# A change to a kernel

A Trainium2 kernel in Tile. Each change is traced through the code before it is run; then its result is given, and at the end why.

## The inputs

From the reference program:

~~~python
D_MODEL = 1024
BATCH = 1
SEQ = 1024
DEPTH = 1
CHUNK = 64
HEAD_SIZE = 64
D_RWKV = D_MODEL
N_RWKV_HEADS = D_RWKV // HEAD_SIZE
D_CONV = D_MODEL
CONV_WIDTH = 31
D_DECAY_LORA = 64
D_AAA_LORA = 64
D_GATE_LORA = 128
D_FF = 4 * D_MODEL
N_BRANCHES = 2
RMS_EPS = 1e-6
LN_EPS = 1e-5
GN_EPS = 64e-5
DECAY_OFFSET = 0.5
COL_RKV = 3 * D_RWKV
COL_GLU = 2 * D_CONV
COL_GATE = N_BRANCHES * D_MODEL
IN_COLS = COL_RKV + COL_GLU + COL_GATE
kernel_name = "hybrid_rwkv7_conformer_gated_block"
_drawn_inputs = setup_inputs
def setup_inputs(seed: int = 0) -> dict:
    key = jax.random.key(seed)
    ks = iter(jax.random.split(key, 40))
    L = DEPTH
    f32 = jnp.float32
    def nrm(shape, scale):
        return jax.random.normal(next(ks), shape, f32) * scale
    def unif(shape, lo, hi):
        return jax.random.uniform(next(ks), shape, f32, minval=lo, maxval=hi)
    return {
        "x": nrm((BATCH, SEQ, D_MODEL), 1.0),
        "norm_mix_g": 1.0 + nrm((L, D_MODEL), 0.05),
        "w_in": nrm((L, D_MODEL, IN_COLS), D_MODEL ** -0.5),
        "b_gate": nrm((L, COL_GATE), 0.1),
        "mu_rkv": unif((L, COL_RKV), 0.0, 1.0),
        "mu_lora": unif((L, 3, D_MODEL), 0.0, 1.0),
        "decay_w0": unif((L, D_RWKV), -3.0, 2.0),
        "decay_w1": nrm((L, D_MODEL, D_DECAY_LORA), D_MODEL ** -0.5),
        "decay_w2": nrm((L, D_DECAY_LORA, D_RWKV), 0.1),
        "aaa_a0": nrm((L, D_RWKV), 0.1),
        "aaa_a1": nrm((L, D_MODEL, D_AAA_LORA), D_MODEL ** -0.5),
        "aaa_a2": nrm((L, D_AAA_LORA, D_RWKV), 0.5 * D_AAA_LORA ** -0.5),
        "gate_g1": nrm((L, D_MODEL, D_GATE_LORA), D_MODEL ** -0.5),
        "gate_g2": nrm((L, D_GATE_LORA, D_RWKV), D_GATE_LORA ** -0.5),
        "k_k": 0.85 + nrm((L, D_RWKV), 0.05),
        "k_a": 1.0 + nrm((L, D_RWKV), 0.05),
        "r_k": nrm((L, N_RWKV_HEADS, HEAD_SIZE), 0.1),
        "ln_x_g": 1.0 + nrm((L, D_RWKV), 0.05),
        "ln_x_b": nrm((L, D_RWKV), 0.02),
        "w_rwkv_proj": nrm((L, D_RWKV, D_MODEL), D_RWKV ** -0.5),
        "conv_w": nrm((L, CONV_WIDTH, D_CONV), CONV_WIDTH ** -0.5),
        "conv_b": nrm((L, D_CONV), 0.02),
        "conv_ln_g": 1.0 + nrm((L, D_CONV), 0.05),
        "conv_ln_b": nrm((L, D_CONV), 0.02),
        "w_conv_proj": nrm((L, D_CONV, D_MODEL), D_CONV ** -0.5),
        "w_out": nrm((L, D_MODEL, D_MODEL), D_MODEL ** -0.5),
        "norm_ff_g": 1.0 + nrm((L, D_MODEL), 0.05),
        "w_ff1": nrm((L, D_MODEL, D_FF), D_MODEL ** -0.5),
        "w_ff2": nrm((L, D_FF, D_MODEL), 0.5 * D_FF ** -0.5),
        "norm_final_g": 1.0 + nrm((D_MODEL,), 0.05),
    }
def setup_inputs(seed=0):
    import zlib
    import numpy as np
    out = dict(_drawn_inputs(seed))
    spreads = {}
    factors = {'b_gate': 3.61,
     'aaa_a0': 4.065,
     'k_k': 46.693,
     'k_a': 3.643,
     'ln_x_g': 4.235,
     'ln_x_b': 8.0,
     'conv_b': 4.549,
     'conv_ln_g': 3.055,
     'conv_ln_b': 8.0,
     'norm_ff_g': 3.24}
    for name, (base, spread) in spreads.items():
        noise = np.random.default_rng([zlib.crc32(name.encode()), seed]).standard_normal(out[name].shape)
        drawn = base * np.exp(spread * noise) if base else spread * noise
        out[name] = __import__('jax').numpy.asarray(drawn.astype(out[name].dtype))
    for name, factor in factors.items():
        out[name] = (out[name] * factor).astype(out[name].dtype)
    return out
~~~

## The kernel

This version passes the check below. Parts that the changes do not touch are left out, as marked.

~~~python
import math
from contextlib import ExitStack
import numpy as np
import concourse.bass as bass
import concourse.tile as tile
from concourse import mybir
from concourse._compat import with_exitstack
F32 = mybir.dt.float32
F32R = mybir.dt.float32r
AF = mybir.ActivationFunctionType
ALU = mybir.AluOpType
PSUM = bass.MemoryType.PSUM
DRAM = bass.MemoryType.DRAM
P = 128
T = 1024
NK = 8
SEG = 512
NSEG = 2
NCH = 8
CW = 31
TICK = 1800.0
GAP = 2000.0
DSHARE = 0.8
# ... lines 24 to 30 left out
RMS_EPS = 1e-6
LN_EPS = 1e-5
GN_EPS = 64e-5
VEC_NAMES = [
    "gmix", "bga", "bgc", "mur", "muk", "muv", "ml0", "ml1", "ml2", "w0", "a0", "kk", "ka",
    "rk", "lxg", "lxb", "cb", "clg", "clb", "nff", "nfin",
]
VOFF = {n: 8 * i for i, n in enumerate(VEC_NAMES)}
# ... lines 39 to 61 left out
def tile_hybrid_block(ctx: ExitStack, tc: tile.TileContext, xT, win, wap, wcp, wop, wf1, wf2,
                      vec, convw, wa1, g1, w2a2, g2, consts, eye16, out, dbg=None):
    nc = tc.nc
    class Ordered:
        def __init__(self, engine, price, on):
# ... lines 67 to 69 left out
            self.last = None
            self.work = 0.0
        def __getattr__(self, name):
            f = getattr(self.engine, name)
            def issue(*a, **k):
                ins = f(*a, **k)
                self.work += self.price(*a, **k)
                if self.on:
                    if self.last is not None:
                        tc.add_manual_dep(ins.ins, self.last.name, mybir.DependencyInfo(
                            mybir.DependencyClass.NoSync, mybir.DependencyReason.DATA), reason="order")
                    self.last = ins.ins
                else:
                    self.last = None
# ... lines 84 to 99 left out
    cp = ctx.enter_context(tc.tile_pool(name="cp", bufs=1))
    big = ctx.enter_context(tc.tile_pool(name="big", bufs=2))
    wp = ctx.enter_context(tc.tile_pool(name="wp", bufs=2))
    gp = ctx.enter_context(tc.tile_pool(name="gp", bufs=3, space=PSUM))
    lp = ctx.enter_context(tc.tile_pool(name="lp", bufs=1, space=PSUM))
    mp = ctx.enter_context(tc.tile_pool(name="mp", bufs=2, space=PSUM))
    chp = ctx.enter_context(tc.tile_pool(name="chp", bufs=1, space=PSUM))
    op = ctx.enter_context(tc.tile_pool(name="op", bufs=1, space=PSUM))
    dr = ctx.enter_context(tc.tile_pool(name="dr", bufs=1, space=DRAM))
    def dtile(name, shape):
        return dr.tile(shape, F32, tag=name, name=name)
    a_d = [dtile(f"a_d{i}", [P, T]) for i in range(NK)]
    c_d = [dtile(f"c_d{i}", [P, T]) for i in range(NK)]
    ga_d = [dtile(f"ga_d{i}", [P, T]) for i in range(NK)]
    gc_d = [dtile(f"gc_d{i}", [P, T]) for i in range(NK)]
    y_d = [dtile(f"y_d{i}", [P, T]) for i in range(NK)]
    z_d = [dtile(f"z_d{i}", [P, T]) for i in range(NK)]
    al_d = [dtile(f"al_d{i}", [P, T]) for i in range(NK)]
    bn_d = [dtile(f"bn_d{i}", [P, T]) for i in range(NK)]
    tg_d = dtile("tg_d", [P, T])
# ... lines 120 to 123 left out
    cst = cp.tile([P, NCONST], F32, tag="cst", name="cst")
    vt = cp.tile([P, NVEC], F32, tag="vt", name="vt")
    cw = cp.tile([P, NK, CW], F32, tag="cw", name="cw")
    nps = ExitStack()
    np_ = nps.enter_context(tc.tile_pool(name="np", bufs=1))
    xt = np_.tile([P, NK, T], F32, tag="xt", name="xt")
    for kt in range(NK):
        sync.dma_start(xt[:, kt, 0:SEG], xT[kt * P : (kt + 1) * P, 0:SEG])
    sync.dma_start(cst, consts[:, 0:NCONST])
    bones = np_.tile([P, P], F32, tag="bones", name="bones")
    sync.dma_start(bones, consts[:, C_BO : C_BO + P])
    sync.dma_start(vt, vec)
    for kt in range(NK):
        sync.dma_start(xt[:, kt, SEG:T], xT[kt * P : (kt + 1) * P, SEG:T])
    sync.dma_start(cw, convw)
    gm = cst[:, C_GM : C_GM + 128].rearrange("p (a t) -> p a t", a=2)
# ... lines 140 to 146 stand in the diff
    act.activation(bonr, bones, AF.Copy)
    sm = np_.tile([P, SEG], F32, tag="sm", name="sm")
    sync.dma_start(sm, consts[:, C_SM : C_SM + SEG])
    scanmask = cp.tile([P, SEG], mybir.dt.bfloat16, tag="scanmask", name="scanmask")
    act.activation(scanmask, sm, AF.Copy)
    def v(n, i):
        return vt[:, VOFF[n] + i : VOFF[n] + i + 1]
    drv = {}
    def derive(name, src, n, s1, s2):
        t = cp.tile([P, n], F32, tag=name, name=name)
        dve.tensor_scalar(out=t, in0=vt[:, VOFF[src] : VOFF[src] + n], scalar1=s1, scalar2=s2,
                          op0=ALU.mult, op1=ALU.add)
        drv[name] = t
    derive("omu", "mur", 24, -1.0, 1.0)
    derive("oml", "ml0", 24, -1.0, 1.0)
    derive("hbg", "bga", 16, 0.5, 0.0)
# ... lines 163 to 166 left out
    derive("hclg", "clg", 8, 0.5, 0.0)
    derive("hclb", "clb", 8, 0.5, 0.0)
    dve.tensor_scalar(out=cw, in0=cw, scalar1=0.5, scalar2=None, op0=ALU.mult)
    derive("ncb", "cb", 8, -1.0, 0.0)
    cws = cp.tile([P, NK, 16], F32, tag="cws", name="cws")
    cwe = cw[:, :, 0:30].rearrange("p k (a two) -> p k a two", two=2)
    dve.tensor_copy(cws[:, :, 0:1], cw[:, :, 0:1])
    dve.tensor_tensor(out=cws[:, :, 1:16], in0=cwe[:, :, :, 1], in1=cw[:, :, 2:31:2], op=ALU.add)
    def dv(n, i):
        return drv[n][:, i : i + 1]
    def gev(name):
        return wp.tile([P, SEG], F32, tag="gev", name=name)
    nload = [0]
    def load_weight(src):
        raw = wp.tile([P, 4, P], F32, tag="raw", name="raw")
        sync.dma_start(raw, src)
        def halve():
            hi = wp.tile([P, 4, P], F32R, tag="whi", name="whi")
            lo = wp.tile([P, 4, P], F32R, tag="wlo", name="wlo")
            act.activation(hi, raw, AF.Copy)
            eng = pool if nload[0] % 2 else dve
            nload[0] += 1
            eng.tensor_tensor(out=lo, in0=raw, in1=hi.bitcast(F32), op=ALU.subtract)
            return hi, lo
        return halve
    def split(hi, lo, src, eng=None):
        act.activation(hi, src, AF.Copy)
        (eng or dve).tensor_tensor(out=lo, in0=src, in1=hi.bitcast(F32), op=ALU.subtract)
    WAIT = "wait"
    def stream(pick):
        after = []
        def halves():
            while True:
                u = pick()
                if u is None:
                    return
# ... lines 203 to 209 stand in the diff
        def follow():
            todo = after[:]
            after.clear()
            for f in todo:
                g = f()
                if g is not None:
                    after.append(g)
        ahead = halves()
        q = []
        def fetch():
            while len(q) < 2 and not (q and q[-1][0] is WAIT):
                e = next(ahead, None)
                if e is None:
# ... lines 223 to 230 stand in the diff
            if not q:
                break
            if q[0][0] is WAIT:
                q.pop(0)
                follow()
                yield False
                continue
# ... lines 238 to 245 stand in the diff
            whi, wlo = w
            _, rhs, evac, segs = u
            if kh == 0:
                ps = {s: gp.tile([P, SEG], F32, tag="g", name="g") for s in segs}
            n = 0
            for s in segs:
                for k4 in range(4):
                    kt = 4 * kh + k4
                    rh, rl = rhs(kt, s)
                    pe.matmul(ps[s], whi[:, k4, :], rh, start=(kt == 0), stop=False)
                    pe.matmul(ps[s], whi[:, k4, :], rl, start=False, stop=False)
                    pe.matmul(ps[s], wlo[:, k4, :], rh, start=False, stop=(kt == 7))
                    follow()
                    if n == 1:
                        halve_next()
                    n += 1
                    if kt == 7:
                        after.append(lambda evac=evac, s=s, p=ps[s]: evac(s, p))
                    yield True
        while after:
            follow()
    def run(units):
        todo = list(units)
        for _ in stream(lambda: todo.pop(0) if todo else None):
            pass
    def gemm(wsrc, rhs, evac, segs=(0, 1)):
        run([(wsrc, rhs, evac, segs)])
    def wview(w, m):
        return w[m].rearrange("p (k c) -> p k c", c=P)
    def rms_scale(acc, eps):
# ... lines 276 to 288 stand in the diff
        pool.memset(zc, 0.0)
# ... lines 290 to 296 stand in the diff
                sq = np_.tile([P, SEG], F32, tag="sq", name="sq", bufs=3)
                if kt == 0:
                    act.activation(acc, xt[:, kt, sl], AF.Square)
# ... lines 300 to 317 stand in the diff
        tp = st.enter_context(tc.tile_pool(name="tp", bufs=5))
        rp = st.enter_context(tc.tile_pool(name="rp", bufs=3))
        qp = st.enter_context(tc.tile_pool(name="qp", bufs=4))
        def t2k(name):
            return tp.tile([P, SEG], F32, tag="t2k", name=name)
        def lps():
            return lp.tile([P, SEG], F32, tag="l", name="l")
# ... lines 325 to 359 stand in the diff
            sw, sa = zt("sav", "sw"), zt("sav", "sa")
            r1w, r1a = zt("stv", "r1w"), zt("stv", "r1a")
            r2, xw = zt("bkt", "r2"), zt("bkt", "xw", F32)
            for tgt, src, hi, lo in ((sw, w2a2[0:64], H0, H1), (sa, w2a2[64:128], H1, H0)):
                for i in range(NSEG):
                    cs = slice(i * SEG, (i + 1) * SEG)
                    raw = qp.tile([P, SEG], F32, tag="pl", name="zraw")
                    sync.dma_start(raw[H0], src[:, cs])
                    sync.dma_start(raw[H1], src[:, cs])
                    full = qp.tile([P, SEG], F32R, tag="mr", name="zfull")
                    act.activation(full[lo], raw[lo], AF.Copy)
                    act.activation(tgt[i][hi], raw[hi], AF.Copy)
                    dve.tensor_tensor(out=tgt[i][lo], in0=raw[lo], in1=full.bitcast(F32)[lo], op=ALU.subtract)
            def ev(s, ps):
                act.activation(xw[s][H0], ps[H0], AF.Tanh)
                act.activation(xw[s][H1], ps[H1], AF.Copy)
                for r1, own, other in ((r1w, H0, H1), (r1a, H1, H0)):
                    act.activation(r1[s][own], xw[s][own], AF.Copy)
                    act.activation(r1[s][other], xw[s][own], AF.Copy)
                    dve.tensor_tensor(out=r2[s][own], in0=xw[s][own], in1=r1[s].bitcast(F32)[own],
                                      op=ALU.subtract)
            yield from lora1(wa1, [(0, 0), (1, 64)], 64, ev)
            ZA.append((sw, sa, r1w, r1a, r2))
        ZA = []
        def second_layer(_):
            sw, sa, r1w, r1a, r2 = ZA[0]
            for p in range(NK):
                i, cs = p // 4, slice((p % 4) * P, (p % 4 + 1) * P)
                for s in range(NSEG):
                    sl = slice(s * SEG, (s + 1) * SEG)
                    pss = []
                    for wt_, r1, own in ((sw, r1w, H0), (sa, r1a, H1)):
# ... lines 392 to 394 left out
                        pss.append(ps)
                    yield
                    for ps, nm, dst in zip(pss, ("hw0", "ha0"), (z_d, al_d)):
                        t = qp.tile([P, SEG], F32, tag="pr", name="za")
                        act.activation(t, ps, AF.Tanh, bias=dv(nm, p), scale=0.5)
                        if dst is z_d:
                            dve.tensor_scalar(out=t, in0=t, scalar1=0.5, scalar2=0.5, op0=ALU.mult, op1=ALU.add)
                        sync.dma_start(dst[p][:, sl], t)
        def gate_lora():
            def ev(s, ps):
                t = gev("xg")
                act.activation(t, ps, AF.Tanh, scale=0.5)
                dve.tensor_scalar(out=t, in0=t, scalar1=0.5, scalar2=0.5, op0=ALU.mult, op1=ALU.add)
# ... lines 408 to 410 left out
        def u_rkv(p, which):
            base = "rkv".index(which)
            last = sp.tile([P, 1], F32, tag="last", name="last", bufs=2)
            def evac(s, ps):
                sh = sp.tile([P, SEG + 1], F32, tag="sh", name="sh")
                if s == 0:
                    dve.memset(sh[:, 0:1], 0.0)
                else:
                    dve.tensor_copy(sh[:, 0:1], last)
                act.activation(sh[:, 1 : SEG + 1], ps, AF.Copy, scale=v("mur", 8 * base + p))
                def rest():
                    t = rp.tile([P, SEG], F32, tag=which, name=which)
                    dve.scalar_tensor_tensor(out=t, in0=ps, scalar=dv("omu", 8 * base + p),
                                             in1=sh[:, 0:SEG], op0=ALU.mult, op1=ALU.add)
                    if s == 0:
                        dve.tensor_copy(last, sh[:, SEG : SEG + 1])
                    RKV[which, NSEG * p + s] = t
                return lambda: rest
            return (wview(win, 8 * base + p), hrhs, evac, (0, 1))
        D = {}
        def parts(src):
            hi = sp.tile([P, SEG], F32R, tag="hsh", name="hsh", bufs=2)
            act.activation(hi, src, AF.Copy)
            lo = sp.tile([P, SEG], F32R, tag="hsl", name="hsl", bufs=2)
            return src, hi, lo
        def parts_lo(src, hi, lo, eng=None):
            (eng or dve).tensor_tensor(out=lo, in0=src, in1=hi.bitcast(F32), op=ALU.subtract)
# ... lines 438 to 442 left out
        def prep(i):
            p, s = divmod(i, NSEG)
            sl = slice(s * SEG, (s + 1) * SEG)
# ... lines 446 to 451 left out
            sq = t2k("sq")
            act.activation(sq, k, AF.Square, scale=v("kk", p))
            yield
            hs = parts(sq)
# ... lines 456 to 460 left out
            dve.tensor_tensor_scan(out=cum, data0=scanmask, data1=sg, initial=0.0,
                                   op0=ALU.mult, op1=ALU.add)
            yield
            act.activation(wt[:, :, 1:65], ch(cum), AF.Exp, scale=-KAPPA)
# ... lines 465 to 663 left out
        def chain(i):
# ... lines 665 to 669 left out
            for c in range(NCH):
# ... lines 671 to 676 left out
                rs = sp.tile([P, 64], F32, tag="rsb", name="rsb", bufs=2)
# ... lines 678 to 681 left out
                last = s == NSEG - 1 and c == NCH - 1
                if not last:
                    stw = sp.tile([P, 64], F32, tag="stw", name="stw", bufs=2)
                    for h in range(2):
                        act.activation(stw[hr[h]], Q["stv"][hr[h], h, j, :], AF.Copy,
                                       scale=wc[hr[h], c, 0:1])
# ... lines 688 to 693 left out
                if not last:
# ... lines 695 to 702 left out
                    for h in range(2):
                        dve.scalar_tensor_tensor(out=nstv[hr[h], h, nj, :], in0=ps3[hr[h]],
                                                 scalar=wc[hr[h], c, 0:1], in1=stw[hr[h]],
                                                 op0=ALU.mult, op1=ALU.add)
# ... lines 707 to 709 left out
                if c == NCH - 1:
                    o = E["o"] = sp.tile([P, SEG], F32, tag="gno", name="o")
                    act.activation(o, po.rearrange("p c t -> p (c t)"), AF.Copy)
                yield
        def group_norm(i):
            p, s = divmod(i, NSEG)
            sl = slice(s * SEG, (s + 1) * SEG)
# ... lines 717 to 723 left out
            dve.scalar_tensor_tensor(out=o, in0=ps, scalar=-1.0 / 64, in1=o, op0=ALU.mult, op1=ALU.add)
            yield
            sq = sp.tile([P, SEG], F32, tag="gns", name="gsq")
            act.activation(sq, o, AF.Square)
            hs = parts(sq)
# ... lines 729 to 734 left out
            act.activation(sq, ps, AF.Ln, scale=1.0 / 64, bias=bias[:, 0:1])
            yield
            yield
            act.activation(sq, sq, AF.Exp, scale=-0.5)
            for _ in range(3):
                yield
            dve.tensor_tensor(out=o, in0=o, in1=sq, op=ALU.mult)
# ... lines 742 to 747 left out
            dve.scalar_tensor_tensor(out=o, in0=o, scalar=v("lxg", p), in1=bn, op0=ALU.mult, op1=ALU.add)
# ... lines 749 to 751 left out
        def glu_units(p):
            U = {}
            def ev_b(s, ps):
                U[s] = gev("thb")
                act.activation(U[s], ps, AF.Tanh, scale=0.5)
            def ev_a(s, ps):
                if s == 0:
                    while convs:
                        conv_ops(1, dve.work + TICK)
# ... lines 761 to 763 left out
                dve.scalar_tensor_tensor(
                    out=U["u"][:, :, a : a + SEG // 2].rearrange("p a n -> p n a"),
                    in0=U[s].rearrange("p (n a) -> p n a", a=2), scalar=1.0,
                    in1=ps.rearrange("p (n a) -> p n a", a=2), op0=ALU.add, op1=ALU.mult)
                if s == NSEG - 1:
                    convs.append(conv(p, U["u"]))
            return [(wview(win, 32 + p), hrhs, ev_b, (0, 1)), (wview(win, 24 + p), hrhs, ev_a, (0, 1))]
        def conv(p, u):
# ... lines 772 to 774 left out
            fa = sp.tile([P, SEG], F32, tag="fa", name="fa")
            fb = sp.tile([P, 1 + SEG], F32, tag="fb", name="fb")
            pool.memset(fb[:, 0:1], 0.0)
            act.activation(fa, tap(x0, 0), AF.Copy, scale=cw[:, p, 30:31])
            act.activation(fb[:, 1:], tap(x1, 0), AF.Copy, scale=cw[:, p, 29:30])
            yield
            for a in range(1, 16):
                if a == 12:
                    done.add(("conv", p))
                for f, x, w in ((fa, x0, 30 - 2 * a), (fb[:, 1:], x1, 29 - 2 * a)):
                    if w >= 0:
                        dve.scalar_tensor_tensor(out=f, in0=tap(x, a), scalar=cw[:, p, w : w + 1], in1=f,
                                                 op0=ALU.mult, op1=ALU.add)
                        yield
            xs = x0
            dve.tensor_tensor(out=xs, in0=x0, in1=x1, op=ALU.add)
            yield
            y0 = x1[:, 0:SEG]
            dve.scalar_tensor_tensor(out=y0, in0=fa, scalar=v("cb", p), in1=fb[:, 0:SEG],
                                     op0=ALU.add, op1=ALU.add)
            yield
            dve.scalar_tensor_tensor(out=fa, in0=fa, scalar=dv("ncb", p), in1=fb[:, 1:],
                                     op0=ALU.add, op1=ALU.add)
            sync.dma_start(c_d[p][:, 0:SEG], y0)
            yield
            for a in range(16):
                dve.scalar_tensor_tensor(out=fa, in0=tap(xs, a), scalar=cws[:, p, 15 - a : 16 - a], in1=fa,
                                         op0=ALU.mult, op1=ALU.subtract if a == 0 else ALU.add)
# ... lines 803 to 816 stand in the diff
        todo = [(passed(), [u_rkv(0, "k"), decay_and_a, u_rkv(0, "r"), u_rkv(0, "v"), gate_lora])]
        for p in range(NK):
            if p:
# ... lines 820 to 826 stand in the diff
                n = next((j for j, (ready, _) in enumerate(todo) if ready()), None)
                if n is None:
                    return WAIT if todo else None
                now.extend(todo.pop(n)[1])
            return now.pop(0)
        G = stream(pick)
        def large(until):
            while pe.work < until:
                e = next(G, None)
                if not e:
                    return e is not None
            return True
        def need(which, i):
            while (which, i) not in RKV:
                if TRACE: print("need", which, i)
                if not next(G):
                    raise RuntimeError((which, i))
        def conv_ops(n, until):
            while convs and n > 0 and dve.work < until:
                n -= 1
                if next(convs[0], "end") == "end":
                    convs.pop(0)
        NI = NK * NSEG
        PLAN = [(1, 2, prep), (24, 0, group_norm), (15, 2, front0), (24, 2, front1), (35, 2, v_tm), (29, 2, invert)]
        PLAN = [(t % NT, d - t // NT, n, f) for n, (t, d, f) in enumerate(PLAN)]
        while not ZA:
            next(G)
# ... lines 854 to 856 left out
        behind = 0
        n = 0
        za = second_layer(0)
        for _ in range(4):
            next(za)
            large(pe.work + TICK)
        pe0 = pe.work
        for i in range(-2, NI + 1):
            if i == -2:
                live = [(len(PLAN), za)]
            for t in range(NT):
                if i == NI and t > 20:
                    continue
                n += 1
                d0 = dve.work
                if t == 0 and 0 <= i < NI:
                    live.append((-1, chain(i)))
                live += [(rank, f(i + d)) for t0, d, rank, f in PLAN if t0 == t and 0 <= i + d < NI]
                live.sort(key=lambda g: g[0])
                live = [g for g in live if next(g[1], "end") != "end"]
                if TRACE and pe.work > pe0 + n * TICK: print("tick over", i, t, pe.work - pe0 - n * TICK)
# ... lines 878 to 884 stand in the diff
            large(pe.work + TICK)
            conv_ops(2, dve.work + TICK)
        for e in (dve, act, pool, sync):
            e.on = False
    lt_ = ctx.enter_context(tc.tile_pool(name="late", bufs=1))
    wk = ctx.enter_context(tc.tile_pool(name="wk", bufs=4))
    def wkt(name):
        return wk.tile([P, SEG], F32, tag="wk", name=name)
    def acts(name):
        return [(lt_.tile([P, T], F32R, tag="act", name=f"{name}h{i}", bufs=16),
                 lt_.tile([P, T], F32R, tag="act", name=f"{name}l{i}", bufs=16)) for i in range(NK)]
    def arhs(tiles):
        def f(kt, s):
# ... lines 898 to 903 stand in the diff
    sync.dma_start(g2t, g2)
    tg = ta_.tile([P, T], F32, tag="tg", name="tg")
    sync.dma_start(tg, tg_d)
    A = acts("a")
    for kt in range(NK):
        for s in range(NSEG):
            sl = slice(s * SEG, (s + 1) * SEG)
            large(pe.work + GAP)
            y3 = wkt("y3")
            sync.dma_start(y3, a_d[kt][:, sl])
            ps = lp.tile([P, SEG], F32, tag="l", name="l")
            pe.matmul(ps, g2t[:, kt * P : (kt + 1) * P], tg[:, sl], start=True, stop=True)
            dve.scalar_tensor_tensor(out=y3, in0=y3, scalar=v("lxb", kt), in1=ps, op0=ALU.add, op1=ALU.mult)
# ... lines 917 to 955 stand in the diff
        def f(s, ps):
            sl = slice(s * SEG, (s + 1) * SEG)
            g = wkt("ga")
            sync.dma_start(g, ga_d[m][:, sl])
# ... lines 960 to 989 stand in the diff
    def ev_pc(m):
        def f(s, ps):
            sl = slice(s * SEG, (s + 1) * SEG)
            g = wkt("gc")
            sync.dma_start(g, gc_d[m][:, sl])
            ya = wkt("ya")
            sync.dma_start(ya, y_d[m][:, sl])
            dve.scalar_tensor_tensor(out=g, in0=g, scalar=1.0, in1=ps, op0=ALU.add, op1=ALU.mult)
            dve.scalar_tensor_tensor(out=g, in0=g, scalar=0.5, in1=ya, op0=ALU.mult, op1=ALU.add)
            split(Y[m][0][:, sl], Y[m][1][:, sl], g)
        return f
    def crhs(kt, s):
# ... lines 1002 to 1008 stand in the diff
    def add_square(s, m, acc, src):
        if m == 0:
            act.activation(acc, src, AF.Square)
        else:
            t = wkt("sq")
            act.activation(t, src, AF.Square)
            dve.tensor_tensor(out=acc, in0=acc, in1=t, op=ALU.add)
    def ev_x1(m):
        def f(s, ps):
            sl = slice(s * SEG, (s + 1) * SEG)
            t = wkt("xr")
            sync.dma_start(t, xT[m * P : (m + 1) * P, sl])
            dve.scalar_tensor_tensor(out=x1[m][:, sl], in0=ps, scalar=0.5, in1=t, op0=ALU.mult, op1=ALU.add)
            add_square(s, m, nacc[s], x1[m][:, sl])
# ... lines 1023 to 1038 stand in the diff
    for g in range(NG):
        Fh = acts(f"f{g}_")
        def ev_f(i):
            def f(s, ps):
                sl = slice(s * SEG, (s + 1) * SEG)
                t = wkt("fr")
                act.activation(t, ps, AF.Relu)
# ... lines 1046 to 1053 stand in the diff
            def f(s, ps):
                sl = slice(s * SEG, (s + 1) * SEG)
                dve.tensor_tensor(out=x1[m][:, sl], in0=x1[m][:, sl], in1=ps, op=ALU.add)
                if lastg:
                    add_square(s, m, fa[s], x1[m][:, sl])
            return f
        if not lastg:
            for m in range(NK):
                gemm(wview(wf2, 8 * g + m), arhs(Fh), ev_2(m))
        else:
# ... lines 1064 to 1070 stand in the diff
                    dve.scalar_tensor_tensor(out=t, in0=x1[m][:, sl], scalar=v("nfin", m), in1=rs,
                                             op0=ALU.mult, op1=ALU.mult)
                    sync.dma_start(out[m * P : (m + 1) * P, sl], t)
def host_arrays(x, norm_mix_g, w_in, b_gate, mu_rkv, mu_lora, decay_w0, decay_w1, decay_w2,
                aaa_a0, aaa_a1, aaa_a2, gate_g1, gate_g2, k_k, k_a, r_k, ln_x_g, ln_x_b,
                w_rwkv_proj, conv_w, conv_b, conv_ln_g, conv_ln_b, w_conv_proj, w_out,
                norm_ff_g, w_ff1, w_ff2, norm_final_g):
    c = np.ascontiguousarray
    def wl(w):
        k, m = w.shape
        return c(w.reshape(k // 1024, 8, P, m // P, P).transpose(0, 3, 2, 1, 4)).reshape(-1, P, 1024)
    def cols(a):
        return np.asarray(a).reshape(-1, P).T
# ... lines 1084 to 1090 left out
    return {
        "xT": c(a(x)[0].T),
        "win": wl(a(w_in)[0]), "wap": wl(a(w_rwkv_proj)[0]), "wcp": wl(a(w_conv_proj)[0]),
        "wop": wl(a(w_out)[0]), "wf1": wl(a(w_ff1)[0]), "wf2": wl(a(w_ff2)[0]),
# ... lines 1095 to 1103 left out
def kernel(**inputs):
# ... lines 1105 to 1108 left out
    args = [nc.dram_tensor(n, z.shape, mybir.dt.from_np(z.dtype), kind="ExternalInput").ap()
            for n, z in arrays.items()]
    args.append(nc.dram_tensor("outT", (1024, 1024), F32, kind="ExternalOutput").ap())
# ... lines 1112 to 1114 left out
    return np.ascontiguousarray(r.results[0]["outT"].T).reshape(1, 1024, 1024)
~~~

## The check

Each version is built for the chip and then run in the instruction-level simulator with its race detector on. The run must end, and the outputs must be finite and agree with the reference within bounds. A version can fail by a data race, a semaphore race, a deadlock, NaN or inf, wrong values, a read of memory that it has not written, or a refusal by the build. The simulator fills memory that was never written with NaN and refuses most reads of bytes that still belong to an earlier tile. Tile gives a tile its slot at its first write; tiles of one tag take their slots in the order in which the code first writes them, while other ready work may be reordered; a deadlock over slots is found when the kernel is built.

## Change 1, to the kernel above

~~~diff
--- before.py
+++ after.py
@@ -140,7 +140,10 @@
     m16 = cst[:, C_M16 : C_M16 + 64]
     ident = cst[:, C_ID : C_ID + P]
     ones = cst[:, C_ON : C_ON + P]
-    bias = cp.tile([P, 2], F32, tag="bias", name="bias")
+    bias = cp.tile([P, 4], F32, tag="bias", name="bias")
+    B_RMS, B_LN = 2, 3
+    pool.memset(bias[:, 2:3], RMS_EPS)
+    pool.memset(bias[:, 3:4], LN_EPS)
     pool.memset(bias[:, 0:1], GN_EPS)
     pool.memset(bias[:, 1:2], math.log(256.0))
     bonr = cp.tile([P, P], F32R, tag="bonr", name="bonr")
@@ -203,7 +206,9 @@
                 if u is WAIT:
                     yield WAIT, None, None
                 elif callable(u):
-                    yield u, None, None
+                    g = u()
+                    next(g)
+                    yield g, None, lambda g=g: next(g)
                 else:
                     for kh in range(2):
                         yield u, kh, load_weight(u[0][:, 4 * kh : 4 * kh + 4, :])
@@ -223,8 +228,8 @@
                     return
                 q.append(list(e) + [None])
         def halve_next():
-            if q and q[0][1] is not None and q[0][3] is None:
-                q[0][3] = q[0][2]()
+            if q and q[0][2] is not None and q[0][3] is None:
+                q[0][3] = q[0][2]() or True
         fetch()
         while True:
             fetch()
@@ -238,8 +243,11 @@
             halve_next()
             u, kh, _, w = q.pop(0)
             if kh is None:
-                for _ in u():
+                fetch()
+                for n, _ in enumerate(u):
                     follow()
+                    if n == 26:
+                        halve_next()
                     yield True
                 continue
             fetch()
@@ -276,13 +284,24 @@
         ps = lp.tile([P, SEG], F32, tag="l", name="l")
         pe.matmul(ps, ones, acc, start=True, stop=True)
         rs = acc
-        dve.tensor_scalar(out=rs, in0=ps, scalar1=eps, scalar2=None, op0=ALU.add)
-        act.activation(rs, rs, AF.Ln)
+        act.activation(rs, ps, AF.Ln, bias=bias[:, eps : eps + 1])
         act.activation(rs, rs, AF.Exp, scale=-0.5)
         return rs
     TP = T + 2
     hhi = big.tile([P, NK, TP], F32R, tag="big", name="hhi")
     hlo = big.tile([P, NK, TP], F32R, tag="big", name="hlo")
+    def hrhs(kt, s):
+        a = 1 + s * SEG
+        return hhi[:, kt, a : a + SEG], hlo[:, kt, a : a + SEG]
+    def gate_unit(n, segs=(0, 1)):
+        m, gi = n % NK, n // NK
+        gd = (ga_d, gc_d)[gi]
+        def evac(s, ps):
+            t = gev("gt")
+            act.activation(t, ps, AF.Tanh, scale=0.5, bias=dv("hbg", 8 * gi + m))
+            sync.dma_start(gd[m][:, s * SEG : (s + 1) * SEG], t)
+        return (wview(win, 40 + n), hrhs, evac, segs)
+    EARLY = 4
     with nps:
         zc = np_.tile([P, NK, 2], F32, tag="zc", name="zc")
         zd = np_.tile([P, 520], F32, tag="zd", name="zd")
@@ -290,7 +309,7 @@
         pool.memset(zd, 0.0)
         act.activation(hhi[:, :, 0:1], zc[:, :, 0:1], AF.Copy)
         act.activation(hlo[:, :, 0:1], zc[:, :, 0:1], AF.Copy)
-        for s in range(NSEG):
+        def squares(s):
             sl = slice(s * SEG, (s + 1) * SEG)
             acc = np_.tile([P, SEG], F32, tag="acc", name="acc", bufs=2)
             for kt in range(NK):
@@ -300,18 +319,23 @@
                 else:
                     act.activation(sq, xt[:, kt, sl], AF.Square)
                     dve.tensor_tensor(out=acc, in0=acc, in1=sq, op=ALU.add)
-            rs = rms_scale(acc, RMS_EPS)
+            return acc
+        def norm(s, acc):
+            sl = slice(s * SEG, (s + 1) * SEG)
+            rs = rms_scale(acc, B_RMS)
             for kt in range(NK):
                 h = np_.tile([P, SEG], F32, tag="h", name="h", bufs=3)
                 dve.scalar_tensor_tensor(out=h, in0=xt[:, kt, sl], scalar=v("gmix", kt), in1=rs,
                                          op0=ALU.mult, op1=ALU.mult)
                 hs = slice(1 + s * SEG, 1 + (s + 1) * SEG)
                 split(hhi[:, kt, hs], hlo[:, kt, hs], h, dve if kt % 2 else pool)
+        norm(0, squares(0))
+        acc1 = squares(1)
+        run([gate_unit(0, (0,))])
+        norm(1, acc1)
+        run([gate_unit(n, (0,)) for n in range(1, EARLY)])
         for d in scr_x + scr_z:
             sync.dma_start(d.rearrange("(p f) -> p f", p=P), zd)
-    def hrhs(kt, s):
-        a = 1 + s * SEG
-        return hhi[:, kt, a : a + SEG], hlo[:, kt, a : a + SEG]
     H0, H1 = slice(0, 64), slice(64, 128)
     with ExitStack() as st:
         sp = st.enter_context(tc.tile_pool(name="sp", bufs=1))
@@ -325,35 +349,49 @@
         def ch(ap):
             return ap.rearrange("p (c t) -> p c t", t=64)
         def lora1(wsrc, mus, ncols, evac):
-            ps = [gp.tile([P, SEG], F32, tag="g", name="g") for _ in range(NSEG)]
-            for kh in range(2):
+            raws = []
+            def load(kh):
                 raw = wp.tile([P, 4, P], F32, tag="raw", name="raw")
                 sync.dma_start(raw, wsrc[:, 4 * kh : 4 * kh + 4, :])
-                for cur in (True, False):
-                    wm = gev("wm").rearrange("p (k c) -> p k c", c=P)
+                raws.append(raw)
+            def parts_of(kh, cur):
+                wm = gev("wm").rearrange("p (k c) -> p k c", c=P)
+                for k4 in range(4):
+                    kt = 4 * kh + k4
+                    for mu, c0 in mus:
+                        col = (dv("oml", 8 * mu + kt) if cur else v(f"ml{mu}", kt))
+                        dve.tensor_scalar(out=wm[:, k4, c0 : c0 + ncols],
+                                          in0=raws[kh][:, k4, c0 : c0 + ncols], scalar1=col,
+                                          scalar2=None, op0=ALU.mult)
+                whi = wp.tile([P, 4, P], F32R, tag="whi", name="whi")
+                wlo = wp.tile([P, 4, P], F32R, tag="wlo", name="wlo")
+                split(whi, wlo, wm)
+                return whi, wlo
+            pieces = [(kh, cur) for kh in range(2) for cur in (True, False)]
+            load(0)
+            yield
+            w = parts_of(*pieces[0])
+            yield
+            ps = [gp.tile([P, SEG], F32, tag="g", name="g") for _ in range(NSEG)]
+            for n, (kh, cur) in enumerate(pieces):
+                whi, wlo = w
+                if n == 0:
+                    load(1)
+                for s in range(NSEG):
                     for k4 in range(4):
                         kt = 4 * kh + k4
-                        for mu, c0 in mus:
-                            col = (dv("oml", 8 * mu + kt) if cur else v(f"ml{mu}", kt))
-                            dve.tensor_scalar(out=wm[:, k4, c0 : c0 + ncols],
-                                              in0=raw[:, k4, c0 : c0 + ncols], scalar1=col,
-                                              scalar2=None, op0=ALU.mult)
-                    whi = wp.tile([P, 4, P], F32R, tag="whi", name="whi")
-                    wlo = wp.tile([P, 4, P], F32R, tag="wlo", name="wlo")
-                    split(whi, wlo, wm)
-                    for s in range(NSEG):
-                        for k4 in range(4):
-                            kt = 4 * kh + k4
-                            a = s * SEG + (1 if cur else 0)
-                            rh, rl = hhi[:, kt, a : a + SEG], hlo[:, kt, a : a + SEG]
-                            first = kh == 0 and cur and k4 == 0
-                            last = kh == 1 and not cur and k4 == 3
-                            pe.matmul(ps[s], whi[:, k4, :], rh, start=first, stop=False)
-                            pe.matmul(ps[s], whi[:, k4, :], rl, start=False, stop=False)
-                            pe.matmul(ps[s], wlo[:, k4, :], rh, start=False, stop=last)
-                            if last:
-                                evac(s, ps[s])
-                            yield
+                        a = s * SEG + (1 if cur else 0)
+                        rh, rl = hhi[:, kt, a : a + SEG], hlo[:, kt, a : a + SEG]
+                        first = n == 0 and k4 == 0
+                        last = n == 3 and k4 == 3
+                        pe.matmul(ps[s], whi[:, k4, :], rh, start=first, stop=False)
+                        pe.matmul(ps[s], whi[:, k4, :], rl, start=False, stop=False)
+                        pe.matmul(ps[s], wlo[:, k4, :], rh, start=False, stop=last)
+                        if s == 0 and k4 == 2 and n < 3:
+                            w = parts_of(*pieces[n + 1])
+                        if last:
+                            evac(s, ps[s])
+                        yield
         def zt(tag, name, dt=F32R):
             return [qp.tile([P, SEG], dt, tag=tag, name=f"{name}{i}") for i in range(NSEG)]
         def decay_and_a():
@@ -803,14 +841,6 @@
                 yield
             sync.dma_start(c_d[p][:, SEG:T], fa)
             done.add(("c_d", p))
-        def gate_unit(n):
-            m, gi = n % NK, n // NK
-            gd = (ga_d, gc_d)[gi]
-            def evac(s, ps):
-                t = gev("gt")
-                act.activation(t, ps, AF.Tanh, scale=0.5, bias=dv("hbg", 8 * gi + m))
-                sync.dma_start(gd[m][:, s * SEG : (s + 1) * SEG], t)
-            return (wview(win, 40 + n), hrhs, evac, (0, 1))
         done = set()
         def passed(*names):
             return lambda: all(i < 0 or (n, i) in done for n, i in names)
@@ -820,7 +850,7 @@
                 i = NSEG * p + NSEG - 1 - 3
                 todo += [(passed((n, i)), [u_rkv(p, n)]) for n in "krv"]
         todo += [(lambda p=p: p == 0 or ("conv", p - 1) in done, glu_units(p)) for p in range(NK)]
-        todo += [(passed(), [gate_unit(n)]) for n in range(2 * NK)]
+        todo += [(passed(), [gate_unit(n, (1,) if n < EARLY else (0, 1))]) for n in range(2 * NK)]
         now = []
         def pick():
             if not now:
@@ -878,7 +908,7 @@
                 large(pe0 + n * TICK)
                 if i == NI:
                     behind = 0
-                conv_ops(2, d0 + TICK * DSHARE - behind)
+                conv_ops(2 if i < NI - 2 else 3, d0 + TICK * (DSHARE if i < NI - 2 else 1.0) - behind)
                 behind = max(0, behind + dve.work - d0 - TICK)
             if TRACE: print("step", i, len(todo), len(convs), pe.work-pe0-n*TICK)
         while any(("c_d", p) not in done for p in range(NK)):
@@ -898,6 +928,8 @@
             h, l = tiles[kt]
             return h[:, s * SEG : (s + 1) * SEG], l[:, s * SEG : (s + 1) * SEG]
         return f
+    cas = ExitStack()
+    ca_ = cas.enter_context(tc.tile_pool(name="ca", bufs=1))
     tas = ExitStack()
     ta_ = tas.enter_context(tc.tile_pool(name="ta", bufs=1))
     g2t = ta_.tile([P, T], F32, tag="g2t", name="g2t")
@@ -917,39 +949,7 @@
             split(A[kt][0][:, sl], A[kt][1][:, sl], y3, pool if kt % 2 else dve)
     while large(pe.work + 1):
         pass
-    mean = [None, None]
-    crs = [None, None]
-    def conv_mean(s):
-        sl = slice(s * SEG, (s + 1) * SEG)
-        acc = lt_.tile([P, SEG], F32, tag="cmean", name="cmean", bufs=2)
-        for kt in range(NK):
-            if kt == 0:
-                sync.dma_start(acc, c_d[kt][:, sl])
-            else:
-                c = wkt("cl")
-                sync.dma_start(c, c_d[kt][:, sl])
-                dve.tensor_tensor(out=acc, in0=acc, in1=c, op=ALU.add)
-        yield
-        ps = lp.tile([P, SEG], F32, tag="l", name="l")
-        pe.matmul(ps, ones, acc, start=True, stop=True)
-        act.activation(acc, ps, AF.Copy)
-        mean[s] = acc
-        yield
-    def conv_var(s):
-        sl = slice(s * SEG, (s + 1) * SEG)
-        acc = lt_.tile([P, SEG], F32, tag="cvar", name="cvar", bufs=2)
-        for kt in range(NK):
-            c = wkt("cl")
-            sync.dma_start(c, c_d[kt][:, sl])
-            dve.tensor_tensor(out=c, in0=c, in1=mean[s], op=ALU.subtract)
-            if kt == 0:
-                act.activation(acc, c, AF.Square)
-            else:
-                act.activation(c, c, AF.Square)
-                dve.tensor_tensor(out=acc, in0=acc, in1=c, op=ALU.add)
-        yield
-        crs[s] = rms_scale(acc, LN_EPS)
-        yield
+    tas.close()
     chi = big.tile([P, NK, TP], F32R, tag="big", name="chi")
     clo = big.tile([P, NK, TP], F32R, tag="big", name="clo")
     def ev_pa(m):
@@ -960,30 +960,53 @@
             dve.scalar_tensor_tensor(out=g, in0=g, scalar=1.0, in1=ps, op0=ALU.add, op1=ALU.mult)
             sync.dma_start(y_d[m][:, sl], g)
         return f
-    def conv_act(kt, s):
-        sl = slice(s * SEG, (s + 1) * SEG)
-        c = wkt("cn")
-        sync.dma_start(c, c_d[kt][:, sl])
-        dve.tensor_tensor(out=c, in0=c, in1=mean[s], op=ALU.subtract)
-        dve.tensor_tensor(out=c, in0=c, in1=crs[s], op=ALU.mult)
-        th = wkt("cth")
-        act.activation(th, c, AF.Tanh, scale=dv("hclg", kt), bias=dv("hclb", kt))
-        act.activation(c, c, AF.Identity, scale=v("clg", kt), bias=v("clb", kt))
-        dve.scalar_tensor_tensor(out=c, in0=th, scalar=1.0, in1=c, op0=ALU.add, op1=ALU.mult)
-        split(chi[:, kt, s:T:NSEG], clo[:, kt, s:T:NSEG], c, pool)
     def conv_branch():
-        for f in (conv_mean, conv_var):
-            for _ in zip(f(0), f(1)):
-                yield
+        C = [[ca_.tile([P, SEG], F32, tag=f"c{kt}_{s}", name=f"c{kt}_{s}") for s in range(NSEG)] for kt in range(NK)]
+        acc = [lt_.tile([P, SEG], F32, tag="cmean", name="cmean", bufs=2) for s in range(NSEG)]
+        for s in range(NSEG):
+            for kt in range(NK):
+                sync.dma_start(C[kt][s], c_d[kt][:, s * SEG : (s + 1) * SEG])
+            dve.tensor_tensor(out=acc[s], in0=C[0][s], in1=C[1][s], op=ALU.add)
+            for kt in range(2, NK):
+                dve.tensor_tensor(out=acc[s], in0=acc[s], in1=C[kt][s], op=ALU.add)
+        yield 4
+        for s in range(NSEG):
+            ps = lp.tile([P, SEG], F32, tag="l", name="l")
+            pe.matmul(ps, ones, acc[s], start=True, stop=True)
+            act.activation(acc[s], ps, AF.Copy)
+            yield 1
+        var = [lt_.tile([P, SEG], F32, tag="cvar", name="cvar", bufs=2) for s in range(NSEG)]
+        for s in range(NSEG):
+            for kt in range(NK):
+                dve.tensor_tensor(out=C[kt][s], in0=C[kt][s], in1=acc[s], op=ALU.subtract)
+                if kt == 0:
+                    act.activation(var[s], C[kt][s], AF.Square)
+                else:
+                    sq = wkt("csq")
+                    act.activation(sq, C[kt][s], AF.Square)
+                    dve.tensor_tensor(out=var[s], in0=var[s], in1=sq, op=ALU.add)
+        yield 6
+        for s in range(NSEG):
+            rms_scale(var[s], B_LN)
+            yield 1
         for kt in range(NK):
             for s in range(NSEG):
-                conv_act(kt, s)
-            if kt % 2:
-                yield
+                c = C[kt][s]
+                dve.tensor_tensor(out=c, in0=c, in1=var[s], op=ALU.mult)
+                th = wkt("cth")
+                act.activation(th, c, AF.Tanh, scale=dv("hclg", kt), bias=dv("hclb", kt))
+                act.activation(c, c, AF.Identity, scale=v("clg", kt), bias=v("clb", kt))
+                dve.scalar_tensor_tensor(out=c, in0=th, scalar=1.0, in1=c, op0=ALU.add, op1=ALU.mult)
+                split(chi[:, kt, s:T:NSEG], clo[:, kt, s:T:NSEG], c, pool)
+                yield 1
+    pause = 0
     background = conv_branch()
-    for m in range(NK):
-        next(background, None)
-        gemm(wview(wap, m), arhs(A), ev_pa(m))
+    wa_units = [(wview(wap, m), arhs(A), ev_pa(m), (0, 1)) for m in range(NK)]
+    for n, _ in enumerate(stream(lambda: wa_units.pop(0) if wa_units else None)):
+        if n % 4 == 0:
+            pause -= 1
+            if pause <= 0:
+                pause = next(background, 1000)
     for _ in background:
         pass
     Y = acts("y")
@@ -1002,7 +1025,7 @@
         return chi[:, kt, s * SEG : (s + 1) * SEG], clo[:, kt, s * SEG : (s + 1) * SEG]
     for m in range(NK):
         gemm(wview(wcp, m), crhs, ev_pc(m))
-    tas.close()
+    cas.close()
     xp = ctx.enter_context(tc.tile_pool(name="xp", bufs=1))
     x1 = [xp.tile([P, T], F32, tag=f"x1_{m}", name=f"x1_{m}") for m in range(NK)]
     nacc = [lt_.tile([P, SEG], F32, tag="cvar", name=f"nacc{s}", bufs=2) for s in range(NSEG)]
@@ -1023,16 +1046,19 @@
         return f
     h2h = big.tile([P, NK, TP], F32R, tag="big", name="h2h")
     h2l = big.tile([P, NK, TP], F32R, tag="big", name="h2l")
-    for s in range(NSEG):
-        for m in range(NK):
-            gemm(wview(wop, m), arhs(Y), ev_x1(m), segs=(s,))
-        rs = rms_scale(nacc[s], RMS_EPS)
+    def norm2(s):
+        rs = rms_scale(nacc[s], B_RMS)
         sl = slice(s * SEG, (s + 1) * SEG)
         for kt in range(NK):
             t = wkt("h2")
             dve.scalar_tensor_tensor(out=t, in0=x1[kt][:, sl], scalar=v("nff", kt), in1=rs,
                                      op0=ALU.mult, op1=ALU.mult)
             split(h2h[:, kt, sl], h2l[:, kt, sl], t, dve if kt % 2 else pool)
+    for s in range(NSEG):
+        for m in range(NK):
+            gemm(wview(wop, m), arhs(Y), ev_x1(m), segs=(s,))
+            if s == 1 and m == 0:
+                norm2(0)
     def h2rhs(kt, s):
         return h2h[:, kt, s * SEG : (s + 1) * SEG], h2l[:, kt, s * SEG : (s + 1) * SEG]
     NG = 4
@@ -1046,8 +1072,11 @@
                 act.activation(t, t, AF.Square)
                 split(Fh[i][0][:, sl], Fh[i][1][:, sl], t)
             return f
-        for i in range(NK):
-            gemm(wview(wf1, 8 * g + i), h2rhs, ev_f(i))
+        for segs in ((0,), (1,)) if g == 0 else ((0, 1),):
+            for i in range(NK):
+                gemm(wview(wf1, 8 * g + i), h2rhs, ev_f(i), segs=segs)
+                if g == 0 and segs == (0,) and i == 0:
+                    norm2(1)
         lastg = g == NG - 1
         fa = [lt_.tile([P, SEG], F32, tag="cmean", name=f"fa{s}", bufs=2) for s in range(NSEG)] if lastg else None
         def ev_2(m):
@@ -1064,7 +1093,7 @@
             for s in range(NSEG):
                 for m in range(NK):
                     gemm(wview(wf2, 8 * g + m), arhs(Fh), ev_2(m), segs=(s,))
-                rs = rms_scale(fa[s], RMS_EPS)
+                rs = rms_scale(fa[s], B_RMS)
                 sl = slice(s * SEG, (s + 1) * SEG)
                 for m in range(NK):
                     t = wkt("ot")
~~~

### Trace

1. The diff, in order.
- `bias` grows to four columns; `B_RMS`, `B_LN` index two new memsets.
- `halves`: a callable unit becomes a started generator with a second `next(g)` as its "halve".
- `halve_next` tests `q[0][2]` and stores `or True`.
- The callable branch of `stream` gains `fetch()` first and `halve_next()` at `n == 26`. Tags `raw`, `whi`, `wlo`.
- `rms_scale` puts eps in the Ln bias; `hrhs` and `gate_unit` move up; four gate units run early for segment 0 (tags `gev`, `g`).
- The norm is split into `squares` and `norm`.
- `lora1` is restructured: `load(0)`, yield, first piece, yield, then four pieces, with `load(1)` at `n == 0`.
- `gate_unit` takes segments; `conv_ops` limits change.
- A pool `ca` is added; `tas` closes earlier; the conv branch keeps 16 tiles of 2 KiB.
- `norm2`, `segs` in the FF loop and `B_RMS` at the tail.

2. Bias. Are columns 2 and 3 written before being read? `pool.memset(bias[:, 2:3], RMS_EPS)` and the next line stand before every `rms_scale`. Per the Trainium skill's ScalarE page, ACTIVATE computes `func(scale * in + bias)`, so `Ln(ps + eps)` equals the removed add followed by Ln. The `[P, 1]` bias in SBUF is legal. Closed.

3. Early gates. `gate_unit(0, (0,))` reads `hhi[:, kt, 1:513]`, which `norm(0, ...)` writes. `hbg` is derived earlier. Segment 1 of units 0 to 3 comes later through `(1,) if n < EARLY`. Every `ga_d` half for those units has one writer. Closed by that expression.

4. Queue protocol. A callable entry is `[g, None, lambda, None]`. `halve_next` calls `next(g)`, gets None and stores True, so the piece is prepared once. A WAIT entry has `q[0][2]` None and is skipped. `decay_and_a` has no yield before `yield from lora1(...)`, so the first `next(g)` runs its prelude and `load(0)`. The protocol closes; its buffers follow.

5. Buffers of `raw`. Both `load_weight` and `lora1` write `wp.tile([P, 4, P], F32, tag="raw", ...)`. The pool is `tc.tile_pool(name="wp", bufs=2)` and neither call passes `bufs`, so there are two slots. A `raw` tile of a weight is freed by its `halve()`. A `raw` tile of `lora1` is freed after its second use in `parts_of`.
The first todo entry is `[u_rkv(0, "k"), decay_and_a, u_rkv(0, "r"), ...]`. Name the halves k0, k1, r0, r1 and the lora loads D0, D1.
- Start: `fetch()` gives q = [k0, k1]; both slots are taken. `halve_next()` halves k0, freeing one.
- Pop k0; `fetch()` gives q = [k1, D]. D0 is loaded into the freed slot. At `n == 1` k1 is halved, so its slot is free.
- Pop k1; `fetch()` gives q = [D, r0]; r0 is loaded into k1's slot. At `n == 1` `halve_next` runs D's second step: `parts_of(0, True)` reads D0. D0 is still needed for piece (0, False).
- Pop D; q = [r0]. The new `fetch()` brings q to [r0, r1] and writes r1's DMA in the code. Slots held now: D0 and r0.
- The generator resumes. At `n == 0` it executes `load(1)`, which writes D1's DMA.
The first-write order of the tag is k0, k1, D0, r0, r1, D1.

6. Can r1 get a slot? D0's last read is `parts_of(*pieces[1])`, at piece 0, `s == 0 and k4 == 2`, loop index 2. It needs `whi`/`wlo` (two slots; the k halves finish their matmuls) and a `gev` slot, none of which depends on r1. So D0 is released and r1 takes its slot. The slots are then r0 and r1.

7. Can D1 get a slot? It needs r0 or r1 released. r0 is released by its `halve()`. Who calls that while D runs? `follow()` runs only evacuations. `halve_next()` is called only at `n == 26` of `enumerate(u)`. r1 is halved later still, after r0 is popped.
Who needs D1 before that? Piece 2 is (1, True). Its `parts_of(*pieces[2])` runs in piece 1 at `s == 0 and k4 == 2`, loop index 8 + 2 = 10. It reads `raws[1]`, which is D1, and then writes a `whi` through `split`.
The code therefore writes piece 2's `whi` at index 10 and r0's `whi` at index 26. Both have tag `whi`, and tiles of a tag are first written in code order. So r0's `act.activation(hi, raw, AF.Copy)` cannot go before piece 2's `act.activation(hi, src, AF.Copy)`.
The cycle is: D1's DMA waits for r0's slot; r0's slot waits for r0's halving; that waits for piece 2's `whi`; that waits for `wm` of piece 2; and `wm` reads D1.

8. Could D1 go before r1 and take D0's slot? r1's DMA stands earlier in the code with the same tag, so its first write comes first. Without the new `fetch()` only r0 would be waiting, and D1 could follow D0 in the second slot. The old branch had that state, so the new line makes the third demand on two slots. Could some r0 not exist? `now.pop(0)` returns `u_rkv(0, "r")` straight after `decay_and_a`, with no WAIT between. The cycle stands on every schedule.

9. `g` banks in `lora1`. The two `ps` tiles are created after the second yield and first written at indices 0 and 4. The three `g` buffers include k's, whose segment 1 evacuation is issued by `follow()` in D's first trips. No cycle with `raw`. Closed.

10. Conv branch. `C` uses 16 × 2,048 = 32,768 bytes in `ca`. With `big` 65,664, `wp` 16,384, `late` 73,728, `wk` 8,192 and `ta` 8,192 the total is 204,928 bytes. The skill's limit is about 208 KiB, leaving about 8,064 for `cp`. The printed `cp` tiles other than `cst` come to about 4 KiB; `NCONST` is left out, so the total cannot be completed. `cst` carries at least 448 columns, 1,792 bytes, which leaves it within the limit on the printed lines.
Order of the tail: `var[s]` is read as 1/std after `rms_scale` overwrites it in place, as `rs = acc` shows. Each `C[kt][s]` holds c minus mean. Closed.

11. `norm2`. `norm2(0)` follows the complete segment 0 loop, so `nacc[0]` is complete. `norm2(1)` follows segment 1 and precedes the `(1,)` pass of `h2rhs`. Closed.

12. Weighing. The wait cycle over the two `raw` slots comes first, in the first lora unit, and depends on no timing. The open `cp` sum is only a small chance of a refusal for space. The forecast is a deadlock over slots found when the kernel is built.

Verdict before the run: it deadlocks (chance of passing: 4 in 100).

### Result

The version deadlocked.

~~~text
DeadlockException: Deadlock detected!
Tile raw_673 (needed by I-674, InstDMACopy from kernel.py::75) is waiting for a slot of tag 'raw' (without tag= or offset=, a tile's tag is its name) of pool 'wp' (bufs=2); all of that tag's slots are held by raw_624, raw_669.
If the tiles on a line above must be live at the same time, raise bufs= for their tag or give some of them another tag.
  line 1141, in kernel: with tile.TileContext(nc) as tc:
~~~

## Trying a fix

Steps 5 to 8 found this cycle: `raw_673`, filled by `I-674`, is D1, and the holders `raw_624` and `raw_669` are r0 and r1. The repair must place each load after the last reads of the slot it takes.

~~~diff
--- before.py
+++ after.py
@@ -244,7 +244,8 @@
             u, kh, _, w = q.pop(0)
             if kh is None:
-                fetch()
                 for n, _ in enumerate(u):
                     follow()
+                    if n == 18:
+                        fetch()
                     if n == 26:
                         halve_next()
@@ -376,6 +377,4 @@
             for n, (kh, cur) in enumerate(pieces):
                 whi, wlo = w
-                if n == 0:
-                    load(1)
                 for s in range(NSEG):
                     for k4 in range(4):
@@ -390,4 +389,6 @@
                         if s == 0 and k4 == 2 and n < 3:
                             w = parts_of(*pieces[n + 1])
+                            if n == 0:
+                                load(1)
                         if last:
                             evac(s, ps[s])
~~~

D1 now follows D0's last read at index 2 and precedes its own use at index 10. r1 follows D1's last read at index 18, and r0 is halved at 26, so two `raw` slots suffice. No tile or byte is added. The remaining risks are a fault in the tail hidden by the build stop, and the incomplete `cp` space sum; both look modest. Chance of passing: 80 in 100.

The patched version passed the check.

The pass confirms that the three hunks together remove the cycle; none was run alone, and nothing was run on a chip. The patch cures the fault and gives up part of an overlap that change 1 sought: r1's fetch waits until index 18. "must place each load" is too strong: `bufs=3` for `raw` could serve, if space allows.

## Why change 1 failed

The deciding rule is the one stated in the check: tiles of one tag are first written in code order. It holds for `raw` and, at the same time, for `whi`, so a halving written at index 26 cannot overtake one written at index 10. Before the change the callable branch had no `fetch()`, which left one queued half beside the lora loads.

On a chip. The build stops while the instructions are being ordered, so no program exists and nothing reaches a chip.

The trace in hindsight. Steps 5 to 7 hold and decided the case. Counting ids supports them: 43 ids lie between `raw_624` and `raw_669` besides r0's DMA, matching 24 matmuls, 13 for `parts_of` and 6 for the segment 0 evacuation. Step 8's order of r1 before D1 is borne out by the holders. Step 10's sums recount to 204,928 and about 8,064 bytes; its space verdict rested on left-out lines (`NCONST`, some `derive` calls), and the patched version, with the same pools, settles it by passing. The runs showed no second fault.

To carry over. When a prefetch is added ahead of a generator that itself loads from the same tag, list the tag's first writes in code order. Then check that the release of the slot for which a load waits does not itself need that load, directly or through a second tag such as `whi`. A release may need a tile written later, as D0's does, if that tile does not depend on the waiting load.
